# A change to a kernel

A Trainium2 kernel in raw Bass. Each change is traced through the code before it is run; then its result is given, and at the end why.

## The inputs

From the reference program:

~~~python
D_MODEL = 1024
BATCH = 1
SEQ = 256
DEPTH = 2
DEC_BATCH = 8
DEC_SEQ = 1
PAST_LEN = 1024
PAGE_SIZE = 128
N_A_LAYERS = DEPTH // 2
N_B_LAYERS = DEPTH - N_A_LAYERS
D_PLE = 256
D_FF = 2816
EPS = 1e-6
SSM_EXPAND = 2
D_INNER = SSM_EXPAND * D_MODEL
SSM_HEAD_DIM = 64
SSM_HEADS = D_INNER // SSM_HEAD_DIM
SSM_GROUPS = 8
HEADS_PER_GROUP = SSM_HEADS // SSM_GROUPS
D_STATE = 128
CONV_W = 4
CONV_DIM = D_INNER + 2 * SSM_GROUPS * D_STATE
SSD_CHUNK = 128
ATT_HEAD_DIM = 64
ATT_HEADS = D_MODEL // ATT_HEAD_DIM
ATT_KV_HEADS = 4
ATT_GROUP = ATT_HEADS // ATT_KV_HEADS
WINDOW = 128
Q_BLOCK = 128
ROPE_THETA = 10000.0
kernel_name = "yoco_mamba2_swa_sink_macaron_decoder_step"
F32 = jnp.float32
~~~

The reference program's inputs, by name, type and shape:

~~~text
x_prompt: float32 [1, 256, 1024]
x_sample: float32 [8, 1, 1024]
state_ssm: float32 [1, 8, 32, 64, 128]
state_conv: float32 [1, 8, 3, 4096]
cache_k: float32 [8, 128, 4, 64]
cache_v: float32 [8, 128, 4, 64]
p_prompt: float32 [2, 1, 256, 256]
p_sample: float32 [2, 8, 1, 256]
ffn1_norm: float32 [2, 1024]
ffn1_wi: float32 [2, 1024, 5632]
ffn1_wo: float32 [2, 2816, 1024]
mix_norm: float32 [2, 1024]
ffn2_norm: float32 [2, 1024]
ffn2_wi: float32 [2, 1024, 5632]
ffn2_wo: float32 [2, 2816, 1024]
ple_norm: float32 [2, 1024]
ple_gate: float32 [2, 1024, 1024]
ple_proj: float32 [2, 256, 1024]
ssm_in: float32 [1, 1024, 6176]
ssm_conv_w: float32 [1, 4, 4096]
ssm_conv_b: float32 [1, 4096]
ssm_dt_bias: float32 [1, 32]
ssm_a_log: float32 [1, 32]
ssm_d: float32 [1, 32]
ssm_norm: float32 [1, 2048]
ssm_out: float32 [1, 2048, 1024]
kv_norm: float32 [1024]
w_kv: float32 [1024, 512]
k_norm: float32 [64]
w_q: float32 [1, 1024, 1024]
q_norm: float32 [1, 64]
attn_sinks: float32 [1, 16]
w_o: float32 [1, 1024, 1024]
~~~

## The kernel

This version passes the check below. Parts that the changes do not touch are left out, as marked.

~~~python
from contextlib import ExitStack
import numpy as np
import concourse.bass as bass
from concourse import mybir
F32 = mybir.dt.float32
F32R = mybir.dt.float32r
ACT = mybir.ActivationFunctionType
ALU = mybir.AluOpType
AX = mybir.AxisListType
P = 128
D = 1024
KT = D // P
T = 256
SEQS = 8
N = T + SEQS
# ... lines 16 to 18 left out
XT = 16
G = 8
# ... lines 21 to 43 left out
C_ID, C_TRI, C_ONE, C_BLK, C_ROT, C_COS, C_SIN, C_MASK = 0, 128, 256, 384, 512, 640, 640 + N, 640 + 2 * N
C_IND, C_SEL = C_MASK + 384, C_MASK + 388
C_EPS = C_SEL + G
# ... lines 47 to 55 left out
for _g in range(G):
    SIN += [("conv", 4 * _g + _k) for _k in range(4)] + [("z", _t) for _t in Z_AFTER[_g]]
CONV_TILE = [t_ for _g in range(G) for t_ in (16 + _g, 24 + _g, 2 * _g, 2 * _g + 1)]
LAST_CONV = [SIN.index(("conv", 4 * _g + 3)) for _g in range(G)]
PRE_AT = 7
CHUNK_AT = [14, 17, 21, 25, 30, 35, 41, 46]
# ... lines 62 to 64 left out
DEC_AT = [16, 19, 23, 27, 32, 37, 43, 46]
# ... lines 66 to 76 left out
def h0_turn(g):
    return H0_BUF[:g + 1].count(H0_BUF[g])
# ... lines 79 to 90 left out
def trunk_kernel(nc, weights, xT, pT, cst, vec, convst, ssm0, kcT, vc_in, ck, cv,
                 y_out, ssm_p, conv_t, kv_p, ssm_s, conv_h, k_old, v_old, kv_new):
    dtx_rows = nc.dram_tensor("dtx_rows", (G, SEQS * 256), F32, kind="Internal").ap()
    stat_rows = nc.dram_tensor("stat_rows", (G, N), F32, kind="Internal").ap()
    with ExitStack() as ctx:
# ... lines 96 to 106 left out
        with nc.sbuf_tensor("under", [P, 2 * FT * N], F32) as under:
# ... lines 108 to 111 left out
            crow = under[:, 40 * N + 256:40 * N + 768]
# ... lines 113 to 130 left out
        bank = [ctx.enter_context(nc.psum_tensor(f"bank{b}", [P, 512], F32)) for b in range(4)]
        scores_ = ctx.enter_context(nc.psum_tensor("bank45", [P, 2, 512], F32))
        bank += [scores_[:, 0, :], scores_[:, 1, :]]
        turned = ctx.enter_context(nc.psum_tensor("bank67", [P, 2, 512], F32))
        bank += [turned[:, 0, :], turned[:, 1, :]]
        ident, tri, ones = cs[:, C_ID:C_ID + P], cs[:, C_TRI:C_TRI + P], cs[:, C_ONE:C_ONE + P]
# ... lines 137 to 183 left out
        dec_copied = sem("dec_copied")
        dec_sel = sem("dec_sel")
        dec_read = sem("dec_read")
# ... lines 187 to 196 left out
        ssd_exp = sem("ssd_exp")
# ... lines 198 to 270 left out
        da_d = sb("da_d", [P, XT, SEQS])
        dt_d = sb("dt_d", [P, XT, SEQS])
        dtx_d = sb("dtx_d", [P, G, SEQS, 2])
        bc_d = sb("bc_d", [P, G, SEQS])
        dact = sb("dact", [P, G, 4, SEQS])
# ... lines 276 to 298 left out
        w1 = [guf[:, 576 + 16 * b:592 + 16 * b].rearrange("p (k s) -> p k s", k=2) for b in range(2)]
        w2 = [guf[:, 608 + 16 * b:624 + 16 * b].rearrange("p (k s) -> p k s", k=2) for b in range(2)]
# ... lines 301 to 313 left out
        mx, nmx, esi, es, rs, rr = ([small[:, 8 * n_ + 4 * b:8 * n_ + 4 * b + 4] for b in range(2)] for n_ in range(6))
# ... lines 315 to 319 left out
        def link(eng, step, count, ins):
            count[0] += 1
            ins.then_inc(step, 1)
            eng.wait_ge(step, count[0])
# ... lines 324 to 345 left out
        def _(pe):
# ... lines 347 to 366 left out
            def sums(stage, b_wait=None):
# ... lines 368 to 376 left out
                for k in range(tiles):
                    mm = pe.matmul(bank[4][:, 0:N], ones, sq3[:, k, :], start=k == 0, stop=k == tiles - 1)
# ... lines 379 to 426 left out
            def key_turn():
# ... lines 428 to 431 left out
                for c in range(2):
                    for n_ in range(2):
                        mm = pe.transpose(bank[5][:, 256 * c + 128 * n_:256 * c + 128 * n_ + 128], vf[:, n_, 128 * c:128 * c + 128], ident)
# ... lines 435 to 461 left out
            def transposes(t):
# ... lines 463 to 465 left out
                for b in range(2):
                    for n_ in range(3):
                        mm = pe.transpose(bank[6 + b][:, 128 * n_:128 * n_ + 128], probs[t % 2][:, b, 128 * n_:128 * n_ + 128], ident)
# ... lines 469 to 485 left out
            def decode_scores(kp):
# ... lines 487 to 491 left out
                for q in range(SEQS):
                    for b in range(2):
                        hs = slice(64 * b, 64 * b + 64)
                        c_ = 8 * q + 4 * kp
                        mm = pe.matmul(bank[b][:, c_:c_ + 4], kc[hs, kp, q, :], qf[hs, 4 * kp:4 * kp + 4, T + q], start=True, stop=True)
                if kp == 1:
                    mm.then_inc(dec_p, 1)
            def decode_row_sums():
                pe.wait_ge(q_sin, PAIRS)
                pe.wait_ge(dec_sq, 1)
                for b in range(2):
                    hs = slice(64 * b, 64 * b + 64)
                    mm = pe.matmul(bank[2][hs, 300:301], sq_dec[hs, :], ones[hs, 0:1], start=True, stop=True)
                mm.then_inc(dec_rs, 1)
            def decode_own():
                pe.wait_ge(dec_d, 2)
                pe.transpose(bank[0][:, 128:256], sTd, ident)
                pe.matmul(bank[0][0:64, 256:257], prod[0:64, 0:64], ones[0:64, 0:1], start=True, stop=True)
                pe.matmul(bank[1][64:128, 256:257], prod[64:128, 0:64], ones[64:128, 0:1], start=True, stop=True).then_inc(dec_p, 1)
            def decode_turn():
                pe.wait_ge(dec_d, 3)
                pe.transpose(bank[0][:, 128:256], dP[:, 0:128], ident)
                pe.matmul(bank[1][:, 128:256], ones, dgP, start=True, stop=True).then_inc(dec_p, 1)
            def decode_values():
                pe.wait_ge(dec_d, 4)
                for q in range(SEQS):
                    for kp in range(2):
                        for b in range(2):
                            c_ = 8 * q + 4 * kp
                            mm = pe.matmul(bank[0][64 * b:64 * b + 64, c_:c_ + 4], vc[:, q, 64 * (2 * kp + b):64 * (2 * kp + b) + 64],
                                           pTd[:, 64 * b + c_:64 * b + c_ + 4], start=True, stop=True)
# ... lines 523 to 540 left out
                    elif first and m == 0:
                        pe.wait_ge(a_free, A0[where] + 4)
                    if first and m == 5 and stage == "f1o1":
                        pe.wait_ge(k_std, 1)
                    if first and m == 3 and stage == "o":
                        pe.wait_ge(hl_ready, HREADY[stage] + KT)
                    mm = split_products(bank[m][:, 0:N], s, m, rh, rl, first, False)
                mm.then_inc(unit_used, 1)
            def sout_part(j, tiles, last=False):
                pe.wait_ge(lo_ready, U0["sout"] + j + 1)
                pe.wait_ge(hl_ready, HREADY["sout"] + j + 1)
                for m in tiles:
                    mm = split_products(bank[m][:, 0:N], (U0["sout"] + j) % RING, m, hh[:, j, :], hl[:, j, :], j == 0, False)
                if last:
                    mm.then_inc(unit_used, 1)
            def stage_b(stage, n, after, begun=0):
                h0_ = HREADY[stage]
                if not begun:
                    u, _, s = unit(U0[stage], 0, 0)
                    unit_b(stage, u, s, 0, after, (4, 7, 0, 1, 2, 3, 5, 6) if stage == "f1o1" else FIRST_EMBED_BANK if stage == "f2o0" else (4, 5, 6, 7, 0, 1, 2, 3), True, h0_ + 1)
                    begun = 1
                loops = (n - 2 - begun) // RING
                with pe.Fori(0, loops) as i:
                    for j in range(begun, RING + begun):
                        u, _, s = unit(U0[stage], i, j)
                        unit_b(stage, u, s, i * RING + j, after, range(8), False, i * RING + (h0_ + j + 1))
                for j in range(begun + loops * RING, n - 2):
                    u, _, s = unit(U0[stage], 0, j)
                    unit_b(stage, u, s, j, after, range(8), False, h0_ + j + 1)
                pe.wait_ge(lo_ready, U0[stage] + n)
                pe.wait_ge(hl_ready, h0_ + n)
                for m in range(KT):
                    for j in (n - 2, n - 1):
                        mm = split_products(bank[m][:, 0:N], (U0[stage] + j) % RING, m, hh[:, j, :], hl[:, j, :], False, j == n - 1)
                    if m < KT - 1:
                        mm.then_inc(b_done, 1)
                mm.then_inc(unit_used, 2)
            def embed(stage, layer):
                pe.wait_ge(pl_ready, layer + 1)
                for j in range(2):
                    u, _, s = unit(U0[stage], 0, j)
                    pe.wait_ge(lo_ready, u + 1)
                    for m in range(4):
                        if j == 0:
                            if m == 1:
                                pe.wait_ge(dtx_row, 1)
                            pe.wait_ge(a_free, A0[stage] + 1)
                        else:
                            pe.wait_ge(a_free, A0[stage] + m + 1)
                        for k in range(2):
                            mm = split_products(bank[FIRST_EMBED_BANK[4 * j + m]][:, 0:N], s, 2 * m + k, ph[:, k, :], pl[:, k, :], k == 0, k == 1)
                        mm.then_inc(unit_used if m == 3 else pj_done, 1)
            def embed_piece(n):
                j, m = n // 4, n % 4
                pe.wait_ge(pl_ready, 2)
                pe.wait_ge(lo_ready, U0["pp1"] + j + 1)
                if n < 2:
                    pe.wait_ge(a_free, A0["q"] + 7 + n + 4)
                elif n == 2:
                    pe.wait_ge(dec_rm, 1)
                elif n < 5:
                    pe.wait_ge(s_exp, PAIRS)
                else:
                    pe.wait_ge(a_free, A0["pp1"] + n - 2 + 4)
                for k in range(2):
                    mm = split_products(bank[EMBED_BANK[n]][:, 0:N], (U0["pp1"] + j) % RING, 2 * m + k, ph[:, k, :], pl[:, k, :], k == 0, k == 1)
                mm.then_inc(unit_used if m == 3 else pj_done, 1)
            def chunk_in(k):
                g, c = k // 2, k % 2
                r = slice(128 * c, 128 * c + 128)
                if c == 0:
                    pe.wait_ge(conv_act, 4 * g + 4)
                if k > 0:
                    pe.wait_ge(ssd_read, k)
                pe.matmul(bank[4][:, 0:128], xact[:, 16 + g, r], xact[:, 24 + g, r], start=True, stop=True)
                pe.transpose(bank[4][:, 128:256], xact[:, 16 + g, r], ident)
                pe.transpose(bank[4][:, 256:384], xact[:, 2 * g, r], ident)
                pe.transpose(bank[4][:, 384:512], xact[:, 2 * g + 1, r], ident).then_inc(ssd_in, 1)
                pe.wait_ge(ssd_sel, k + 1)
                if k > 1:
# ... lines 621 to 626 stand in the diff
                pe.matmul(diff, diffLg[k % 2], diffR[c], start=True, stop=False)
                pe.matmul(diff, ident_r, mask_r.unsqueeze(1).to_broadcast([P, 4, P]), start=False, stop=True).then_inc(ssd_diff, 1)
            def chunk_out(k):
                g, c = k // 2, k % 2
                yb = bank[6]
                pe.wait_ge(ssd_mm, k + 1)
                if k == 0:
                    pe.wait_ge(pre_a, 3)
                if g >= 1 and c == 0:
                    pe.wait_ge(ssd_y, g)
                for h in range(4):
                    pe.matmul(yb[64 * (h % 2):64 * (h % 2) + 64, 256 * (h // 2) + 128 * c:256 * (h // 2) + 128 * c + 128],
                              xdt[k % 2][:, 64 * h:64 * h + 64], Dm[k % 2][:, 128 * h:128 * h + 128],
                              start=h < 2, stop=c == 0, skip_group_check=True)
                if k > 0:
                    pe.wait_ge(ssd_carry, k)
                mm = pe.matmul(bank[3][:, 0:256], cbb[k % 2][:, 128:256], xte[k % 2], start=True, stop=True)
                if c == 1:
                    mm = pe.matmul(bank[3][:, 256:512], xact[:, 24 + g, 128:256], h1, start=True, stop=True)
                mm.then_inc(ssd_part, 1)
            def add_inter(g):
                pe.wait_ge(ssd_isc, g + 1)
                for n_ in range(2):
                    mm = pe.matmul(bank[6][:, 256 * n_ + 128:256 * n_ + 256], isc[:, 128 * n_:128 * n_ + 128], ident,
                                   start=False, stop=True, skip_group_check=True)
                mm.then_inc(ssd_tr, 1)
            def decode_rows(g):
                pe.wait_ge(h0_landed[H0_BUF[g]], 16 * h0_turn(g))
# ... lines 655 to 661 stand in the diff
                mm.then_inc(h0_used, 1)
# ... lines 663 to 678 stand in the diff
                else:
                    pe.wait_ge(gated_sq, G)
                pe.wait_ge(dec_read, [d_ + 1 < NORM_AT[g] for d_ in DEC_AT].count(True))
                if g >= 4:
                    pe.wait_ge(gated_std, 1)
                rows = bank[2][32 * (g % 4):32 * (g % 4) + 32, 0:N]
                tiles = 1 if g < G - 1 else 2
                for k in range(tiles):
                    mm = pe.matmul(rows, ones[:, 0:32], gsq[:, k, :], start=k == 0, stop=k == tiles - 1)
                mm.then_inc(gated_sum, 1)
            def sin_unit(j):
                u, _, s = unit(U0["sin"], 0, j)
                out = bank[sin_bank(j)]
                pe.wait_ge(lo_ready, u + 1)
                if j < 7:
                    pe.wait_ge(b_free, sin_bank(j) + 1)
                else:
                    pe.wait_ge(a_free, A0["sin"] + (j - 2 if j < 9 else j + 3))
                for k in range(KT):
                    mm = split_products(out[:, 0:N], s, k, xh[:, k, :], xl[:, k, :], k == 0, k == KT - 1)
                mm.then_inc(unit_used, 1)
            def pre_tokens():
                pe.wait_ge(dt_a_step, 3)
                pe.transpose(bank[4][:, 0:64], dd[:, 0:128], ident[0:64, 0:64])
                pe.transpose(bank[4][:, 64:128], dd[:, 128:256], ident[0:64, 0:64]).then_inc(pre_p, 1)
            def pre_sums():
                pe.wait_ge(pre_d, 1)
                for c in range(2):
                    dta = da4[c][:, 0:HEADS]
                    pe.matmul(bank[5][:, 64 * c:64 * c + 32], tri, dta, start=True, stop=True)
                    pe.matmul(bank[5][:, 64 * c + 32:64 * c + 64], ones, dta, start=True, stop=True)
                    mm = pe.matmul(bank[2][:, 128 * c:128 * c + 128], da4[c], tri, start=True, stop=True)
                mm.then_inc(pre_p, 1)
                pe.wait_ge(pre_d, 2)
                pe.matmul(bank[7][:, 0:256], ones[32:64, :], dgl[32:64], start=True, stop=True)
                pe.matmul(bank[6][:, 0:256], ones[0:32, :], dgl[0:32], start=True, stop=True).then_inc(pre_p, 1)
            def dtx_rows_out():
                pe.wait_ge(b_free, 8 * 1 + 6)
                pe.wait_ge(dec_prod, G)
                pe.transpose(bank[5][:, 0:P], dtx_d[:, :, :, :].rearrange("p g s t -> p (g s t)"), ident).then_inc(dtx_tr, 1)
            ffn_in("f1i0", None)
            stage_b("f1o0", FT, "sin")
            for s_ in range(len(SIN)):
                if s_ == 1:
                    unit_pair("sin", 0)
                elif s_ > 1:
                    sin_unit(s_)
                if s_ == PRE_AT:
                    pre_tokens()
                if s_ == PRE_AT + 3:
                    pre_sums()
                for g in range(G):
                    if s_ == CHUNK_AT[g] + 3:
                        add_inter(g)
                if s_ in DEC_AT:
                    decode_rows(DEC_AT.index(s_))
                for g in range(G):
                    if s_ == CHUNK_AT[g]:
                        chunk_in(2 * g)
                    if s_ == CHUNK_AT[g] + 1:
                        chunk_in(2 * g + 1)
                        chunk_out(2 * g)
                    if s_ == CHUNK_AT[g] + 2:
                        chunk_out(2 * g + 1)
                if s_ in NORM_AT:
                    norm_sums(NORM_AT.index(s_))
                if s_ - 1 in DEC_AT:
# ... lines 746 to 751 stand in the diff
            sout_part(0, (1, 0))
            norm_sums(G - 2)
            sout_part(1, (4, 5, 7, 1, 0))
            pe.wait_ge(ssd_carry, 2 * G)
            sout_part(0, (3,))
            pe.wait_ge(ssd_y, G)
            sout_part(0, (6,))
            norm_sums(G - 1)
            sout_part(1, (3, 6))
            sout_part(2, (4, 5, 7, 1, 0, 3, 6))
            pe.wait_ge(gated_std, 2)
            for j in range(3):
                sout_part(j, (2,), last=True)
            stage_b("sout", XT, "f2i0", 3)
            ffn_in("f2i0", 1, dtx_rows_out)
            embed("pp0", 0)
            stage_b("f2o0", FT, "pg0")
            first_units_p("pg0", 2)
            ffn_in("f1i1", None, rh=xh2, rl=xl2)
            for j in range(4):
                unit_a("kv", 0, j, kv_wait=(j == 0))
            key_sums()
            stage_b("f1o1", FT, "q")
            unit_pair("q", 3)
            key_turn()
            query_unit(2, range(5))
            turn(0)
            query_unit(2, range(5, KT))
            turn(1)
            for s_ in range(3, PAIRS):
                scores(s_ - 3)
                if s_ >= 4:
                    transposes(s_ - 4)
                query_unit(s_)
                turn(s_ - 1)
                if s_ >= 4:
                    weighted_sum(s_ - 4)
            scores(5)
            transposes(4)
            turn(7)
            embed_piece(0)
            embed_piece(1)
            weighted_sum(4)
            scores(6)
            decode_scores(0)
            decode_scores(1)
            decode_row_sums()
            transposes(5)
            scores(7)
            weighted_sum(5)
            decode_own()
            embed_piece(2)
            transposes(6)
            embed_piece(3)
            weighted_sum(6)
            transposes(7)
            decode_turn()
            embed_piece(4)
            decode_values()
            weighted_sum(7)
            for n_ in (5, 6, 7):
                embed_piece(n_)
            pe.wait_ge(a_free, A0["f2i1"] + 4)
            pe.wait_ge(dec_l, 1)
            stage_b("o", 8, "f2i1")
            ffn_in("f2i1", 4)
            stage_b("f2o1", FT, "pg1")
            first_units_p("pg1", 5)
        @block.scalar
        def _(act):
            steps = [0]
            def round_unit(u, q, s):
                act.wait_ge(raw_landed[s], q * 16 + 16)
                act.wait_ge(unit_used, u + 1)
                act.activation(whi[:, s, :], raw[:, s, :], ACT.Copy).then_inc(hi_ready, 1)
            def ahead(stage, i, j):
                if U0[stage] + RING + j < NU:
                    round_unit(*unit(U0[stage] + RING, i, j))
            def late_outers(u):
                for n in range(8 * SEQS):
# ... lines 832 to 978 left out
            def decay_exp(k):
                if k + 1 < 2 * G:
# ... lines 981 to 984 left out
                act.activation(Dm[k % 2], bank[5 + 2 * (k % 2)][:, 0:512], ACT.Exp).then_inc(ssd_exp, 1)
            def copy_rows(g):
                act.wait_ge(h0_used, g + 1)
                if g > 0:
                    act.wait_ge(dec_sel, g)
                act.activation(crow, bank[7][:, 0:512], ACT.Copy).then_inc(dec_copied, 1)
# ... lines 991 to 1000 left out
            for s_ in range(SLOTS):
# ... lines 1002 to 1011 left out
                if s_ == CHUNK_AT[0]:
                    decay_exp(1)
                    conv_silu(SIN[s_ - 2][1])
                if s_ - 1 in CHUNK_AT[1:]:
                    decay_exp(2 * CHUNK_AT.index(s_ - 1) + 1)
                if last == "conv" and s_ != CHUNK_AT[0] - 1:
# ... lines 1018 to 1022 left out
                if s_ in DEC_AT:
                    copy_rows(DEC_AT.index(s_))
# ... lines 1025 to 1027 left out
                if s_ == PRE_AT + 5:
# ... lines 1029 to 1034 left out
                    for b in range(2):
                        hs = slice(64 * b, 64 * b + 64)
                        spread = lambda ps: ps[hs, 0:256].rearrange("p (s k b) -> p b k s", s=SEQS, b=2)[:, b]
                        act.activation(da_d[hs, :, :], spread(bank[6]), ACT.Exp)
# ... lines 1039 to 1041 left out
                if s_ in CHUNK_AT[1:]:
                    decay_exp(2 * CHUNK_AT.index(s_))
# ... lines 1044 to 1059 left out
            act.wait_ge(h0_used, G)
# ... lines 1061 to 1104 left out
            def exps(t):
                p = t % 2
                act.wait_ge(s_max, 2 * t + 1)
                for b in range(2):
                    for c in range(2):
                        n_, cols = 2 * c + b, slice(128 * c, 128 + 256 * c)
                        act.activation(probs[p][:, b, cols], bank[4 + b][:, cols], ACT.Exp, scale=r4[:, 4 * t + n_:4 * t + n_ + 1],
                                       bias=nmx[p][:, n_:n_ + 1], accum_out=rs[p][:, n_:n_ + 1])
# ... lines 1113 to 1130 left out
            act.activation(ident_r, ident, ACT.Copy)
# ... lines 1132 to 1168 left out
            for n_ in (5, 6, 7):
                embed_copy(n_)
# ... lines 1171 to 1178 left out
        def _(dve):
# ... lines 1180 to 1194 left out
            def low_x(m, gain, n_, xh=xh, xl=xl):
                dve.wait_ge(xh_ready, n_ + m + 1)
# ... lines 1197 to 1349 left out
            t_, e_, m_, r_, q_, s2_, a_ = (xact[:, 8 + k, 0:66] for k in range(7))
            n_dt = [0]
            def dt_step(ins):
                link(dve, dt_d_step, n_dt, ins)
            def dt_take():
                dve.wait_ge(unit_used, U0["sin"] + 1 + RING)
                for q in range(4):
                    r, c = slice(32 * q, 32 * q + 32), slice(66 * q, 66 * q + 66)
                    ins = dve.tensor_tensor(t_[r], bank[0][r, c], rstd[r, c], ALU.mult)
                ins.then_inc(a_free, 1)
                dve.wait_ge(a_free, A0["sin"] + 1 + 4)
                dt_step(dve.tensor_scalar(t_, t_, vs[:, V_DTB:V_DTB + 1], None, ALU.add))
                dt_step(dve.scalar_tensor_tensor(out=e_, in0=t_, scalar=-1.0, in1=t_, op0=ALU.mult, op1=ALU.min))
                dt_step(dve.tensor_scalar(m_, t_, 0.0, None, ALU.max))
            def dt_series(ks):
                for k in ks:
                    dt_step(dve.scalar_tensor_tensor(out=a_, in0=a_, scalar=1.0 / k, in1=s2_, op0=ALU.add, op1=ALU.mult))
            def dt_start():
                dve.wait_ge(dt_a_step, 2)
                dt_step(dve.tensor_scalar(r_, e_, 2.0, None, ALU.add))
                dt_step(dve.reciprocal(r_, r_))
                dt_step(dve.tensor_tensor(q_, e_, r_, ALU.mult))
                dt_step(dve.tensor_tensor(s2_, q_, q_, ALU.mult))
                dt_step(dve.tensor_scalar(a_, s2_, 1.0 / 17, None, ALU.mult))
            def dt_end():
                dt_step(dve.scalar_tensor_tensor(out=a_, in0=a_, scalar=1.0, in1=q_, op0=ALU.add, op1=ALU.mult))
                dt_step(dve.scalar_tensor_tensor(out=a_, in0=a_, scalar=2.0, in1=m_, op0=ALU.mult, op1=ALU.add))
                link(dve, dve_step, steps, dve.tensor_scalar(avec[:, :], avec[:, :], -1.0, None, ALU.mult))
                dt_step(dve.tensor_scalar(t_, a_, avec[:, :], None, ALU.mult))
                assert n_dt[0] == DT_STEPS
            def conv_in(s_, c):
                if c >= 4:
                    dve.wait_ge(tail_copied, c - 3)
                take(xraw[:, c % 4, 3:3 + N], "sin", s_)
            def conv_taps(c):
                out, xr = xact[:, CONV_TILE[c], 0:T], xraw[:, c % 4, :]
                dve.wait_ge(conv_first, c + 1)
                for k in range(3):
                    if k > 0:
                        dve.wait_ge(conv_sum, 3 * c + k)
                    dve.scalar_tensor_tensor(out=out, in0=xr[:, k:k + T], scalar=vs[:, V_CW + CT * k + c:V_CW + CT * k + c + 1], in1=out,
                                             op0=ALU.mult, op1=ALU.add).then_inc(conv_sum, 1)
            def z_take(s_, t):
                if t == 8:
                    dve.wait_ge(hist_ready, 1)
                    dve.wait_ge(conv_out, 16)
                take(zs[:, t, :], "sin", s_)
            def pre_tokens():
                dve.wait_ge(pre_p, 1)
                for c in range(2):
                    dve.tensor_copy(dtT[c], bank[4][:, 64 * c + 32:64 * c + 64])
                    ins = dve.tensor_copy(da4[c].rearrange("p (k h) -> p k h", k=4), bank[4][:, 64 * c:64 * c + 32].unsqueeze(1).to_broadcast([P, 4, HEADS]))
                ins.then_inc(pre_d, 1)
                for k in (0, 32):
                    ins = dve.tensor_tensor(dgl[k:k + 32], ident[k:k + 32, k:k + 32].unsqueeze(1).to_broadcast([32, SEQS, HEADS]),
                                            dd[k:k + 32, T:N].unsqueeze(2).to_broadcast([32, SEQS, HEADS]), ALU.mult)
                ins.then_inc(pre_d, 1)
            def pre_sums():
                dve.wait_ge(pre_p, 2)
                cum_ps = bank[5][:, 0:128].rearrange("p (c k h) -> p c k h", c=2, k=2)
                dve.tensor_copy(tok[:, :, 0, :], cum_ps[:, :, 0, :])
                link(dve, dve_step, steps, dve.tensor_copy(tok[:, :, 2, :], cum_ps[:, :, 1, :]))
                dve.tensor_tensor(tok[:, :, 1, :], tok[:, :, 2, :], tok[:, :, 0, :], ALU.subtract).then_inc(pre_d, 1)
                dve.wait_ge(pre_a, 1)
                for k in (32, 96):
                    ins = dve.tensor_tensor(cum4[k:k + 32], bank[2][k:k + 32, 0:256], cum4[k:k + 32].bitcast(F32), ALU.subtract)
                link(dve, dve_step, steps, ins)
            def pre_diff(c):
                R = diffR[c].rearrange("p (k l) -> p k l", k=4)
                ind = lambda n0, n1: cs[n0:n1, C_IND:C_IND + 4].unsqueeze(2).to_broadcast([n1 - n0, 4, P])
                cum_ = cum4[:, P * c:P * c + P].bitcast(F32)
                dve.tensor_tensor(R[0:64], cum_[0:64].unsqueeze(1).to_broadcast([64, 4, P]), ind(0, 64), ALU.mult)
                ins = dve.tensor_scalar(diffL[c][64:128], cum_[64:128], -1.0, None, ALU.mult)
                ins.then_inc(pre_d, 1)
            def pre_decode():
                dve.wait_ge(pre_a, 2)
                dve.tensor_tensor(tok[:, :, 1, :], tok[:, :, 1, :], small[:, N:N + 64].rearrange("p (c h) -> p c h", c=2), ALU.mult).then_inc(tok_ready, 1)
            def decode_read(g):
                dve.wait_ge(dec_sel, g + 1)
                if g == 0:
# ... lines 1430 to 1439 stand in the diff
                return a.unsqueeze(2).to_broadcast([P, 4, 64])
            def chunk_in(k):
                g, c = k // 2, k % 2
                dve.wait_ge(ssd_in, k + 1)
                if k == 0:
                    dve.wait_ge(tok_ready, 1)
                if k >= 2:
                    dve.wait_ge(ssd_part, k - 1)
                dve.tensor_copy(cbb[k % 2], bank[4][:, 0:256])
                dve.tensor_tensor(by_head(xdt[k % 2]), by_head(bank[4][:, 256:512]), heads(dtT[c][:, 4 * g:4 * g + 4]), ALU.mult)
                dve.tensor_tensor(by_head(xte[k % 2]), by_head(bank[4][:, 256:512]), heads(tok[:, c, 1, 4 * g:4 * g + 4]), ALU.mult).then_inc(ssd_read, 1)
            def carry(k):
                g, c = k // 2, k % 2
                dve.wait_ge(ssd_part, k + 1)
                if c == 0:
                    dve.tensor_copy(h1, bank[3][:, 0:256]).then_inc(ssd_carry, 1)
                    return
                if g > 0:
                    dve.wait_ge(ssd_tr, g)
                dve.tensor_tensor(by_head(isc), by_head(bank[3][:, 256:512]), heads(tok[:, 1, 0, 4 * g:4 * g + 4]), ALU.mult).then_inc(ssd_isc, 1)
                link(dve, dve_step, steps, dve.tensor_tensor(by_head(h1), by_head(h1), heads(tok[:, 1, 2, 4 * g:4 * g + 4]), ALU.mult))
                if g >= 2:
                    dve.wait_ge(st_out[g % 2], 16 * (g // 2))
                dve.tensor_tensor(state[:, g % 2, :], h1, bank[3][:, 0:256], ALU.add).then_inc(ssd_carry, 1)
            def decay(k):
                dve.wait_ge(ssd_exp, k + 1)
                dve.wait_ge(ssd_read, k + 1)
                dve.tensor_tensor(by_head(Dm[k % 2]), by_head(Dm[k % 2]), cbb[k % 2][:, 0:128].unsqueeze(1).to_broadcast([P, 4, P]), ALU.mult).then_inc(ssd_mm, 1)
            def finish(g):
                dve.wait_ge(ssd_tr, g + 1)
                for n_ in range(2):
                    xt_ = xact[:, 2 * g + n_, 0:T]
                    ins = dve.scalar_tensor_tensor(out=xt_, in0=xt_, scalar=vs[:, V_D + 2 * g + n_:V_D + 2 * g + n_ + 1],
                                                   in1=bank[6][:, 256 * n_:256 * n_ + 256], op0=ALU.mult, op1=ALU.add)
                ins.then_inc(ssd_y, 1)
            def low_z(t):
                dve.wait_ge(hh_ready, HREADY["sout"] + t + 1)
                dve.tensor_tensor(hl[:, t, :], zs[:, t, :], hh[:, t, :].bitcast(F32), ALU.subtract).then_inc(hl_ready, 1)
            def gate(g):
                dve.wait_ge(z_silu, 2 * g + 2)
                dve.wait_ge(dec_y, g + 1)
                dve.wait_ge(ssd_y, g + 1)
                dve.tensor_tensor(zs[:, 2 * g:2 * g + 2, :], zs[:, 2 * g:2 * g + 2, :], xact[:, 2 * g:2 * g + 2, :], ALU.mult).then_inc(gated, 1)
            def invert_stats(b):
                dve.wait_ge(gated_std, b + 1)
                dve.reciprocal(st, st).then_inc(stat_ready, 1)
            def normed(t):
                dve.scalar_tensor_tensor(out=zs[:, t, :], in0=zs[:, t, :], scalar=vs[:, V_NG + t:V_NG + t + 1],
                                         in1=xact[:, t // 2 * 2, :], op0=ALU.mult, op1=ALU.mult).then_inc(gn_ready, 1)
            for s_ in range(SLOTS):
                kind, i = SIN[s_] if s_ < len(SIN) else ("", 0)
                last, li = SIN[s_ - 1] if 0 < s_ <= len(SIN) else ("", 0)
                if kind == "dt":
                    row_factor("sin")
                    dt_take()
                    ahead("sin", 0, 0)
                if kind == "conv":
                    conv_in(s_, i)
                if kind == "z":
                    z_take(s_, i)
                if s_ - 2 in DEC_AT:
                    decode_read(DEC_AT.index(s_ - 2))
                if last == "conv":
                    conv_taps(li)
                chunks = s_ == CHUNK_AT[0] - 1 or s_ in CHUNK_AT[1:] or s_ - 1 in CHUNK_AT or s_ - 2 in CHUNK_AT
                if 0 < s_ < len(SIN) and not chunks:
                    ahead("sin", 0, s_)
                if s_ == 1:
                    dt_start()
                if s_ == 2:
                    dt_series((15, 13, 11, 9))
                if s_ == 3:
                    dt_series((7, 5, 3))
                    dt_end()
                if s_ == PRE_AT + 1:
                    pre_tokens()
                if s_ == PRE_AT + 3:
                    pre_sums()
                if s_ == PRE_AT + 4:
                    pre_diff(0)
# ... lines 1520 to 1524 left out
                for g in range(G):
                    if s_ == CHUNK_AT[g] + 3:
                        finish(g)
                for g in range(G):
                    if s_ == (CHUNK_AT[g] if g > 0 else CHUNK_AT[0] - 1):
                        chunk_in(2 * g)
                        decay(2 * g)
                    if s_ == CHUNK_AT[g] + 1:
# ... lines 1533 to 1535 left out
                    if s_ == CHUNK_AT[g] + 2:
# ... lines 1537 to 1572 left out
            def decode_step(n_):
                dve.wait_ge(dec_p, n_)
                if n_ == 1:
                    dve.tensor_copy(sTd[:, 0:64], bank[0][:, 0:64])
                    dve.tensor_copy(sTd[:, 64:128], bank[1][:, 0:64]).then_inc(dec_d, 1)
                    dve.tensor_tensor(prod.rearrange("p (a b) -> p a b", a=2)[:, 0, :].rearrange("p (s k i) -> p s k i", s=SEQS, k=2),
                                      qf[:, :, T:N].rearrange("p (k i) s -> p s k i", k=2),
                                      kf[:, :, T:N].rearrange("p k s -> p s k").unsqueeze(3).to_broadcast([P, SEQS, 2, 4]), ALU.mult).then_inc(dec_d, 1)
                elif n_ == 2:
# ... lines 1582 to 1588 left out
                elif n_ == 3:
                    dve.tensor_copy(pTd, bank[0][:, 128:256]).then_inc(dec_d, 1)
                else:
                    for b in range(2):
                        hs = slice(64 * b, 64 * b + 64)
                        od3 = od[hs, :].rearrange("p (s k i) -> p s k i", s=SEQS, k=2)
                        link(dve, dve_step, steps, dve.tensor_tensor(od3, bank[1][hs, 128 + 64 * b:192 + 64 * b].rearrange("p (s k i) -> p s k i", s=SEQS, k=2),
                                                                     vf[hs, :, T:N].rearrange("p k s -> p s k").unsqueeze(3).to_broadcast([64, SEQS, 2, 4]), ALU.mult))
# ... lines 1597 to 1599 left out
            def decode_prob():
# ... lines 1601 to 1604 left out
                dve.tensor_scalar(dgP, ident, dP[:, 128:129], None, ALU.mult).then_inc(dec_d, 1)
# ... lines 1606 to 1615 left out
            def probabilities(t):
# ... lines 1617 to 1620 left out
                dve.tensor_tensor(probs[p][:, :, 0:128], probs[p][:, :, 0:128], rr[p][:, 0:2].unsqueeze(2).to_broadcast([P, 2, 128]), ALU.mult)
                dve.tensor_tensor(probs[p][:, :, 128:384], probs[p][:, :, 128:384], rr[p][:, 2:4].unsqueeze(2).to_broadcast([P, 2, 256]), ALU.mult).then_inc(s_prob, 1)
# ... lines 1623 to 1625 left out
            dve.tensor_scalar(nsink.rearrange("p (t c b) -> p t c b", t=PAIRS, c=2),
                              vs[:, V_SINK:V_SINK + AH].rearrange("p (t b) -> p t b", t=PAIRS).unsqueeze(2).to_broadcast([P, PAIRS, 2, 2]), -1.0, None, ALU.mult)
# ... lines 1628 to 1684 left out
        def _(pool):
# ... lines 1686 to 1703 left out
            taps = lambda k, g0, g1: vs[:, V_CW + CT * k + 4 * g0:V_CW + CT * k + 4 * g1].unsqueeze(2).to_broadcast([P, 4 * (g1 - g0), SEQS])
            link(pool, pool_step, steps, pool.tensor_tensor(hist, convs[:, :, 0, :], taps(0, 0, G), ALU.mult))
            link(pool, pool_step, steps, pool.tensor_tensor(hist, hist, vs[:, V_CB:V_CB + CT].unsqueeze(2).to_broadcast([P, CT, SEQS]), ALU.add))
            for k in (1, 2):
                link(pool, pool_step, steps, pool.tensor_tensor(hwork, convs[:, :, k, :], taps(k, 0, G), ALU.mult))
# ... lines 1709 to 1713 left out
            pool.tensor_copy(ident_r, ident)
            link(pool, pool_step, steps, pool.tensor_scalar(mask_r, tri, -1.0, 1e30, ALU.add, ALU.mult))
            for c in range(2):
                link(pool, pool_step, steps, pool.tensor_copy(diffR[c][64:128].rearrange("p (k l) -> p k l", k=4),
                                                              cs[64:128, C_IND:C_IND + 4].unsqueeze(2).to_broadcast([64, 4, P])))
                ins = pool.tensor_copy(diffL[c][0:64], ones[0:64])
# ... lines 1720 to 1730 left out
            def dec_products(g):
# ... lines 1732 to 1735 left out
                pool.tensor_tensor(t1d[:, tiles, :], dact[:, g, 2:4, :], vs[:, V_D + 2 * g:V_D + 2 * g + 2].unsqueeze(2).to_broadcast([P, 2, SEQS]), ALU.mult)
                pool.tensor_tensor(dtx_d[:, g].rearrange("p s t -> p t s"), dact[:, g, 2:4, :], dt_d[:, tiles, :], ALU.mult)
                pool.tensor_tensor(bc_d[:, g, :], dact[:, g, 0, :], dact[:, g, 1, :], ALU.mult).then_inc(dec_prod, 1)
            def dec_outputs(g):
                tiles = slice(2 * g, 2 * g + 2)
                pool.wait_ge(dec_read, g + 1)
                link(pool, pool_step, steps, pool.tensor_tensor(t1d[:, tiles, :], t1d[:, tiles, :], w1[g % 2], ALU.add))
                pool.tensor_tensor(xact[:, tiles, T:N], t1d[:, tiles, :], w2[g % 2], ALU.add).then_inc(dec_y, 1)
# ... lines 1744 to 1749 left out
            def stats_in(b):
                pool.wait_ge(stat_out, 16 * (b + 1))
                pool.dma_start(xact[:, 8 * b:8 * b + 8:2, :], stat_rows[4 * b:4 * b + 4, :].unsqueeze(0).to_broadcast([P, 4, N])).then_inc(stat_in, 16)
            for s_ in range(SLOTS):
                if s_ in NORM_AT[:G - 1]:
# ... lines 1755 to 1760 left out
                if s_ - 1 in DEC_AT:
                    g = DEC_AT.index(s_ - 1)
# ... lines 1763 to 1766 left out
                if s_ - 2 in DEC_AT:
                    dec_outputs(DEC_AT.index(s_ - 2))
# ... lines 1769 to 1772 left out
                for g in range(G):
                    if s_ == CHUNK_AT[g] + 4:
# ... lines 1775 to 1788 left out
            def late_load(q):
# ... lines 1790 to 1795 left out
                pool.dma_start(late_b(q), dtx_rows[q:q + 1, :].to_broadcast([P, SEQS * 256])).then_inc(late_b_in[q % 2], 16)
            def late_piece(n):
# ... lines 1798 to 1801 left out
                if k < 4:
                    if k == 0:
                        pool.wait_ge(late_a_in[q % 2], 16 * (q // 2 + 1))
                    pool.tensor_tensor(by_head(part), by_head(part), da_bc[:, 2 * k:2 * k + 2, 4 * q:4 * q + 4].unsqueeze(3).to_broadcast([P, 2, 4, 64]),
# ... lines 1806 to 1872 left out
            for b in range(2):
                pool.wait_ge(st_out[b], 16 * G // 2)
# ... lines 1875 to 1885 left out
def constants():
# ... lines 1887 to 1903 left out
    c[:, C_SEL:C_SEL + G] = k % HEADS // 4 == np.arange(G)[None, :]
# ... lines 1905 to 1907 left out
def kernel(**inputs):
# ... lines 1909 to 1939 left out
    ssm0 = a["state_ssm"][0].reshape(SEQS, G, 4, 64, P).transpose(1, 4, 0, 2, 3).reshape(G, P, SEQS * 256)
# ... lines 1941 to 1949 left out
    shapes = {"y": (P, KT, N), "ssm_p": (P, 2048), "conv_t": (P, CT, 3 + SEQS), "kv_p": (2, P, 2, 128), "ssm_s": (G, P, 2048),
# ... lines 1951 to 1964 left out
    ssm_s = o["ssm_s"].reshape(G, P, SEQS, 4, 64).transpose(2, 0, 3, 4, 1).reshape(1, SEQS, HEADS, 64, P)
# ... lines 1966 to 1969 left out
~~~

## The check

Each version is built for the chip and then run in the instruction-level simulator with its race detector on. The run must end, and the outputs must be finite and agree with the reference within bounds. A version can fail by a data race, a semaphore race, a deadlock, NaN or inf, wrong values, a read of memory that it has not written, or a refusal by the build. The simulator fills memory that was never written with NaN and refuses most reads of bytes that still belong to an earlier tile.

## Change 1, to the kernel above

~~~diff
--- before.py
+++ after.py
@@ -621,6 +621,7 @@
                     pe.wait_ge(ssd_exp, k - 1)
                 if c == 1:
                     pe.wait_ge(dec_copied, [d_ < CHUNK_AT[g] + 1 for d_ in DEC_AT].count(True))
+                    pe.wait_ge(dec_read, [d_ < CHUNK_AT[g] for d_ in DEC_AT].count(True))
                 if k == 0:
                     pe.wait_ge(pre_const, 1)
                 diff = bank[5 + 2 * c][:, 0:512]
@@ -655,7 +656,7 @@
                 pe.wait_ge(dec_act, g + 1)
                 pe.wait_ge(ssd_exp, 2 * [c_ + 1 < DEC_AT[g] for c_ in CHUNK_AT].count(True))
                 if g > 0:
-                    pe.wait_ge(dec_copied, g)
+                    pe.wait_ge(dec_read, g)
                 for q in range(SEQS):
                     mm = pe.matmul(bank[7][32 * (q % 4):32 * (q % 4) + 32, 256 * (q // 4):256 * (q // 4) + 256],
                                    dact[:, g, 1, q:q + 1].to_broadcast([P, 32]), h0buf[H0_BUF[g]][:, 256 * q:256 * q + 256], start=True, stop=True)
@@ -663,16 +664,12 @@
             def decode_columns(g):
                 pe.wait_ge(dec_copied, g + 1)
                 pe.wait_ge(dec_prod, g + 1)
-                if g > 0:
-                    pe.wait_ge(dec_read, g)
                 if DEC_AT[g] + 1 > NORM_AT[3]:
                     pe.wait_ge(gated_std, 1)
-                c_ = N + 24 * g
-                for i in range(2):
-                    for t in range(2):
-                        pe.matmul(bank[2][:, c_ + 8 * t + 4 * i:c_ + 8 * t + 4 * i + 4], crow[:, 256 * i + 128 * t:256 * i + 128 * t + 128],
-                                  ident[:, 0:P:32], start=True, stop=True)
-                pe.matmul(bank[2][:, c_ + 16:c_ + 24], ones, bc_d[:, g, :], start=True, stop=True).then_inc(dec_sel, 1)
+                pe.wait_ge(ssd_exp, 2 * [c_ <= DEC_AT[g] for c_ in CHUNK_AT].count(True))
+                for n_ in range(4):
+                    pe.transpose(bank[7][:, P * n_:P * n_ + P], crow[:, P * n_:P * n_ + P], ident)
+                pe.matmul(bank[2][:, N + 8 * g:N + 8 * g + 8], ones, bc_d[:, g, :], start=True, stop=True).then_inc(dec_sel, 1)
             def norm_sums(g):
                 if g < G - 1:
                     pe.wait_ge(gated_pair, g + 1)
@@ -746,6 +743,7 @@
                     decode_columns(DEC_AT.index(s_ - 1))
             pe.wait_ge(ssd_read, 2 * G)
             pe.wait_ge(ssd_exp, 2 * G)
+            pe.wait_ge(dec_read, G)
             sout_part(0, (4, 5, 7))
             add_inter(G - 1)
             pe.wait_ge(a_free, A0["f2i0"] + 4)
@@ -1430,10 +1428,11 @@
                     dve.wait_ge(pre_a, 3)
                 if g >= 2:
                     dve.wait_ge(dec_y, g - 1)
-                c_ = N + 24 * g
-                dve.tensor_tensor(w1[g % 2], bank[2][:, c_ + 16:c_ + 24].unsqueeze(1).to_broadcast([P, 2, SEQS]),
+                by_half = lambda a: a.rearrange("p k (i q) -> p k i q", i=2)
+                dve.tensor_tensor(w1[g % 2], bank[2][:, N + 8 * g:N + 8 * g + 8].unsqueeze(1).to_broadcast([P, 2, SEQS]),
                                   dtx_d[:, g].rearrange("p s t -> p t s"), ALU.mult)
-                dve.tensor_tensor(w2[g % 2], bank[2][:, c_:c_ + 16].rearrange("p (k s) -> p k s", k=2), da_d[:, 2 * g:2 * g + 2, :], ALU.mult).then_inc(dec_read, 1)
+                dve.tensor_tensor(by_half(w2[g % 2]), bank[7][:, 0:512:32].rearrange("p (i k q) -> p k i q", i=2, k=2), by_half(da_d[:, 2 * g:2 * g + 2, :]),
+                                  ALU.mult).then_inc(dec_read, 1)
             def by_head(a):
                 return a.rearrange("p (h w) -> p h w", h=4)
             def heads(a):
~~~

### Trace

1. Hunks in diff order.
 - PE `chunk_in`: for c == 1 adds a wait on `dec_read`, before `diff` in bank 7.
 - `decode_rows`: `dec_copied >= g` becomes `dec_read >= g`, guarding bank 7.
 - `decode_columns`: drops the `dec_read` wait and adds an `ssd_exp` wait. Four transposes of `crow` now go to bank 7, columns 0..511. The `bc_d` sum moves to bank 2, columns N+8g..N+8g+7.
 - Before `sout`: adds `dec_read >= G`.
 - DVE `decode_read`: `w1` reads bank 2 at the new columns. `w2` reads bank 7 columns 0, 32, ..., 480 through a 4-D view, with `by_half` on `w2` and `da_d`.

2. `chunk_in` wait: can it deadlock? Odd chunks run at slots CHUNK_AT+1 = 15, 18, 22, 26, 31, 36, 42, 47. The counts of `d_ < CHUNK_AT[g]` are 0, 1, 2, 3, 4, 5, 6, 7.
 - First real one: slot 18 needs `dec_read` 1, from DVE `decode_read(0)` in slot 18. That needs `dec_sel` 1, from PE slot 17. The DVE work printed ahead of it in slot 18 is the take of unit 18, and PE issues `sin_unit(18)` before `chunk_in(3)`.
 - Middle: slot 31 needs 4, and `decode_read(3)` stands in DVE slot 29.
 - Last: slot 47 needs 7, and `decode_read(6)` stands in slot 45.
 Every producer is reachable, so the printed lines form no cycle.

3. Does the count protect bank 7 between transposes and read? Row slots are 16, 19, 23, 27, 32, 37, 43, 46; columns follow one slot later and the read two later. For g = 0, `chunk_in(3)` in slot 18 could land on the transposed data, and its `dec_read >= 1` holds it. For g = 1 (19/20/21) the next odd chunk is in slot 22 and waits for 2. The exception is g = 7: rows in 46, `chunk_in(15)` in 47, then columns in 47. There `dec_copied` must reach 8 before the diff overwrites the rows, and only seven reads are needed because the eighth transposes have not been issued.

4. `decode_rows(g)` with `dec_read >= g`: is the dropped `dec_copied` still implied? `decode_columns(g-1)` waits `dec_copied >= g`, then raises `dec_sel`; `decode_read(g-1)` waits that and raises `dec_read`. So the new wait is stronger. It is satisfiable: `decode_rows(1)` in slot 19 needs the DVE read of slot 18; `decode_rows(7)` in slot 46 needs the read of slot 45.

5. Removed `dec_read >= g` in `decode_columns`: PE executed the same wait earlier in `decode_rows(g)`, so it still holds. The bank 2 collision between a DVE read of group g-1 and the new `ones` matmul is therefore excluded. The last bank 2 column is 264+56+7 = 327, inside 512. `norm_sums` writes columns 0..263 and keeps its own `dec_read` count, unaltered.

6. Added `ssd_exp` wait in `decode_columns`. For g = 0, starts at or below 16 number one, so the value is 2, and chunks 0 and 1 were issued by slot 15. For g = 4 (DEC 32) five starts give 10, and chunk 9 was issued in slot 31. For g = 7 (DEC 46) eight starts give 16, which needs `decay_exp(15)`. PE issues `chunk_in(15)` earlier in slot 47, and ACT runs `decay_exp(15)` in its slot 47, after `copy_rows(7)` in slot 46. The first lines of `decay_exp` are left out. `chunk_out(14)` before it needs `ssd_mm` 15, from `decay(14)` in DVE slot 46. No printed wait runs backwards, and the exp finishes reading bank 7 before the transposes overwrite it.

7. `crow` as a transpose source: ACT writes all 512 columns on all partitions, and `decode_rows` fills all four quadrants in both 256-column halves. Nothing unwritten is read. `copy_rows(g)` waits `dec_sel >= g`; the increment rides the last matmul, and the tensor-engine page of the Trainium skill says matmuls complete in program order, so the transposes have ended too. Operands are F32, 128x128, and the four outputs fill one 2 KiB bank.

8. After the loop, `dec_read >= G` stands before bank 7 receives `sout` products. DVE `decode_read(7)` is in slot 48 and depends on `dec_sel` 8 from PE slot 47; `dec_y >= 6` comes from Pool, whose outputs for g = 5 are in slot 39. The wait closes both the bank reuse and the cycle question. `sin_bank` is left out; the verdict does not rest on it.

9. Legality of the new `w2` instruction: one tensor input in PSUM (bank 7), one in SBUF, which the PSUM page of the Trainium skill permits. Each operand has a partition dim and three free dims, as the existing `prod` product has. The shapes are [P,2,2,4] three times, so a shape check cannot object.

10. Does each `w2` element read the right column? `decode_rows` puts sequence q on partitions 32*(q%4).., columns 256*(q//4)... With i = q//4, r = q%4 and tile t, the block of `crow` is n_ = 2i+t. The transpose puts partition 32r into bank 7 column 128*n_+32r. The stride-32 view thus has index 4*n_+r = 8i+4t+r, so naming it `(i k q)` is correct.
 The view is then ordered `p i k q`: axis 1 is half, axis 2 is tile. `by_half` is `"p k (i q) -> p k i q"`: axis 1 is tile, axis 2 is half. The instruction pairs axes by position.

11. By hand, destination tile 0, half 1, r = 0 (sequence 4) is position [0,1,0]. The PSUM view at [0,1,0] is index 4, column 128: n_ = 1, half 0, tile 1, i.e. sequence 0, tile 1. The right one is n_ = 2, column 256. Position [1,0,0], tile 1 of sequence 0, reads index 8, column 256, which is sequence 4, tile 0. Positions [0,0,*] and [1,1,*] are right. The removed code wrote column 8t+4i and read `(k s)`, which gave tile-major order, so the permutation is new.
 Is it undone later? `da_d` is indexed properly by k and sequence, and `dec_outputs` adds `w2` straight into `xact[:, tiles, T:N]` by tile and sequence. Nothing swaps it back.

12. Size of the effect: in every group, tile 0 of sequences 4..7 and tile 1 of sequences 0..3 take another sequence's and other heads' state product. All eight decode sequences lose half of their inter-state term. The values are finite, products of real states with `da_d`. They pass through the gate and norm into the decode rows of `y`.

13. Weighing: the semaphore changes appear sound on the printed lines, and no race, cycle or illegal operand was found. The swapped i and k axes are certain on every schedule and visible only in comparison with the reference. The forecast is a run that ends with finite but wrong decode outputs.

Verdict before the run: it gives wrong values (chance of passing: 4 in 100).

### Result

The version passed the check. It also gave the right result on a Trainium2 chip.

## Why change 1 passed

A near version failed with a data race:

~~~text
PsumBankConflict: PSUM bank conflict (core 0): DVE READ(bank67) and the earlier PE WRITE(bank67) both use PSUM bank 7, partitions 0-31, and nothing orders them: the earlier instruction is PE instruction #3096 and engine DVE is only synchronized with PE instructions through #3081.
Prior Instruction I-2497 :  PE Matmult out=[dt.float32@bank67_set+512:[[1024, 128], [1, 264]]] in=[dt.float32r@hh_set:[[5808, 128], [1, 264]], dt.float32r@wlo_set+3968:[[4096, 128], [1, 128]]] start_tensor_calc=False stop_tensor_calc=False tile_size=(128, 128) tile_position=(0, 0) 
[cut]
~~~

From that version to this one:

~~~diff
--- before.py
+++ after.py
@@ -744,4 +744,5 @@
             pe.wait_ge(ssd_read, 2 * G)
             pe.wait_ge(ssd_exp, 2 * G)
+            pe.wait_ge(dec_read, G)
             sout_part(0, (4, 5, 7))
             add_inter(G - 1)
~~~

The change makes VectorE read bank 7 directly: `bank[7][:, 0:512:32]` in `decode_read`, where `w2` formerly came from bank 2. The weakest place is the last group. `decode_read(7)` is in DVE slot 48; PE leaves its slot loop and starts `sout_part(0, (4, 5, 7))`, whose third product goes to bank 7.

`ssd_read` and `ssd_exp` cover the chunks but not this read. `pe.wait_ge(dec_read, G)` covers it: the eighth increment rides the `w2` instruction, so PE cannot write bank 7 first.

The near version lacks only that line. Its message names a DVE read of `bank67` and a PE write of 264 columns at `bank67_set+512`, from `hh` and `wlo`. Offset 3968 is 3 * 1024 + 896, slot 3 and m = 7, so this is very likely one matmul of the first `sout` product in bank 7. The message does not identify the DVE instruction, but the added line holds PE only until `decode_read(7)`, and the seven earlier reads already stand behind the `dec_read` wait in `decode_rows(7)`.

The rule is in the message and on the PSUM page of the Trainium skill: two engines on one bank and quadrant must be ordered. Before the change, DVE read bank 2 here, whose `sout` products come last, behind `gated_std`.

Within the loop, `dec_read` in `decode_rows` and odd `chunk_in` protects bank 7.

The trace in hindsight. Step 10 went wrong. It quoted `by_half` in full, but of the PSUM view only `(i k q)`, and then asserted "The view is then ordered `p i k q`". The target side of that `rearrange` decides the pairing and was never quoted. Destination [k, i, q] needs index 8i + 4k + q; comparing both target orders letter by letter was the check that the step owed.

Steps 11 and 12 rest on that order, and step 13 called the fault certain. The diff itself refutes it: the pattern reads `"p (i k q) -> p k i q"`, so axis 1 of the view is tile and axis 2 is half, as in `by_half`. Position [0,1,0] reads index 8, column 256, which step 11 itself names as the right one. The right results in the simulator and on the chip agree with this.

Step 8 did reach the deciding wait, but only as one check among many, without naming `sout_part(0, (4, 5, 7))` as the write held back. The counts in steps 2, 5 and 6 hold on recount.

To carry over. When a change moves a read to another PSUM bank, find the next writer of that bank after the last loop trip and the wait that holds it. Before calling a rearranged operand permuted, quote both sides of every pattern and compute one element.
